# A change to a kernel

A Trainium2 kernel in raw Bass. Each change is traced through the code before it is run; then its result is given, and at the end why.

## The inputs

From the reference program:

~~~python
D_MODEL = 2048
BATCH = 1
SEQ = 256
DEPTH = 2
EPS = 1e-6
POOL_WINDOWS = (2, 4, 8, 16)
POOL_GROUPS = len(POOL_WINDOWS)
POOL_WIDTH = D_MODEL // 2
POOL_GC = POOL_WIDTH // POOL_GROUPS
DSA_HEADS = 16
DSA_HEAD_DIM = 64
DSA_WIDTH = DSA_HEADS * DSA_HEAD_DIM
IDX_HEADS = 16
IDX_DIM = 64
DSA_MAX_TOPK = 256
Q_BLOCK = 128
SWA_Q_HEADS = 32
SWA_KV_HEADS = 4
SWA_HEAD_DIM = 64
SWA_WIDTH = SWA_Q_HEADS * SWA_HEAD_DIM
WINDOW = 128
NUM_BUCKETS = 32
MAX_DISTANCE = 1024
BIAS_HEADS = 32
EVEN_SPLITS = (POOL_WIDTH, POOL_WIDTH,
               DSA_WIDTH, DSA_HEAD_DIM, DSA_HEAD_DIM,
               DSA_WIDTH,
               IDX_HEADS * IDX_DIM, IDX_DIM, IDX_HEADS)
EVEN_IN = sum(EVEN_SPLITS)
EVEN_OUT_IN = POOL_WIDTH + DSA_WIDTH
ODD_SPLITS = (SWA_WIDTH, SWA_KV_HEADS * SWA_HEAD_DIM, SWA_KV_HEADS * SWA_HEAD_DIM, SWA_WIDTH)
ODD_IN = sum(ODD_SPLITS)
DEPTH_2 = 1
N_HEADS = 8
HEAD_DIM = 128
ATTN_W = N_HEADS * HEAD_DIM
MOBA_BLOCK = 256
MOBA_TOPK = 3
LRU_CONV = 4
def setup_inputs(seed=0):
    out = dict(first_inputs(seed))
    for name, value in second_inputs(seed + 1).items():
        if name != "x":
            out[name + "_2"] = value
    return out
def setup_inputs(seed=0):
    import zlib
    import numpy as np
    out = dict(_drawn_inputs(seed))
    spreads = {}
    factors = {'even_norm': 2.721,
     'even_pool_scale': 5.976,
     'even_q_gain': 8.0,
     'even_k_gain': 8.0,
     'odd_norm': 8.0,
     'odd_q_gain': 8.0,
     'odd_k_gain': 8.0,
     'odd_sinks': 8.775,
     'norm_mix_g_2': 12.13,
     'gate_b_2': 30.915,
     'rel_table_2': 200.0,
     'lru_ba_2': 200.0,
     'lru_bx_2': 200.0,
     'norm_mlp_g_2': 110.139,
     'final_g_2': 21.78,
     'lru_conv_b_2': 64.0,
     'lru_lambda_2': 26.472,
     'w_attn_o_2': 7.786,
     'lru_conv_w_2': 8.0,
     'lru_wa_2': 8.0,
     'lru_wx_2': 8.0,
     'w_lru_o_2': 8.0}
    for name, (base, spread) in spreads.items():
        noise = np.random.default_rng([zlib.crc32(name.encode()), seed]).standard_normal(out[name].shape)
        drawn = base * np.exp(spread * noise) if base else spread * noise
        out[name] = jnp.asarray(drawn.astype(out[name].dtype))
    for name, factor in factors.items():
        out[name] = (out[name] * factor).astype(out[name].dtype)
    return out
~~~

## The kernel

This version passes the check below. Parts that the changes do not touch are left out, as marked.

~~~python
import math
from contextlib import ExitStack, contextmanager
import numpy as np
import concourse.bass as bass
from concourse import mybir
F32 = mybir.dt.float32
F32R = mybir.dt.float32r
ALU = mybir.AluOpType
ACT = mybir.ActivationFunctionType
AX_X = mybir.AxisListType.X
P = 128
T = 256
D = 2048
NT = D // P
HALF = NT // 2
UNIT = HALF * T
EPS = 1e-6
NEG = -1.0e30
SUB = 1024
AHEAD = 4
BLK = 4 * P
DSA_HEADS, SWA_HEADS, MOBA_HEADS = 16, 32, 8
HD = 64
MHD = 128
TOPK = 64
TAKEN = -3.0e38
FUTURE = -1.0e38
ROWS = 384
LN1P_TERMS = 11
POOL_WINDOWS = (2, 4, 8, 16)
L1_PROJ = 1 + 10
L1_BLOCKS = L1_PROJ + 2 + 4
L2_BLOCKS = L1_BLOCKS + 9 + 4
L3_BLOCKS = L2_BLOCKS + 16
MIX_BLOCK = L3_BLOCKS
L1_INDEX, L1_QUERIES, L1_ATTEND, L1_POOL = 16, 32, 48, 80
L2_ORDER = ("q0", "q1", "g0", "q2", "g1", "q3", "g2", "g3")
L2_SUMS = (10, 26, 40, 55)
L2_START = (11, 27, 42, 56)
L3_CONV, L3_GATES, L3_LRU, L3_SC = 28, 48, 59, 48
L1_OUT_TILES = (8, 9, 10, 11, 0, 1, 2, 3, 4, 5, 6, 7, 12, 13, 14, 15)
SMALL = {}
N_SMALL = 0
for _name, _n in (("g_even", NT), ("g_odd", NT), ("g_mix", NT), ("g_mlp", NT), ("g_final", NT),
                  ("pool_scale", HALF), ("dsa_q", 1), ("dsa_k", 1), ("swa_q", 1), ("swa_k", 1),
                  ("gate_b", 3 * NT), ("conv_w", 4 * HALF), ("conv_b", HALF), ("ba", HALF),
                  ("bx", HALF), ("lam", HALF), ("sc_w", 3 * HALF), ("sinks", SWA_HEADS)):
    SMALL[_name] = N_SMALL
    N_SMALL += _n
class Count:
    def __init__(self, sem):
        self.sem, self.base, self.i, self.step = sem, 0, None, 0
    @property
    def value(self):
        return self.base if self.i is None else self.i * self.step + self.base
    def add(self, n=1):
        self.base += n
        return self.value
@contextmanager
def loop(eng, n, steps):
    starts = [c.base for c, _ in steps]
    with eng.Fori(0, n) as i:
        for c, step in steps:
            c.i, c.step = i, step
        yield i
    for (c, step), start in zip(steps, starts):
        assert c.base == start + step, (c.sem, c.base - start, step)
        c.base, c.i = start + n * step, None
class Attention:
    def __init__(self, heads, hd, row0, at):
        self.heads, self.hd, self.row0, self.at = heads, hd, row0, at
        self.per = 512 // (4 * hd)
        self.units = [(g * self.per + c, qt, c == self.per - 1)
                      for g in range(heads // 4 // self.per) for qt in (1, 0) for c in range(self.per)]
    def banks(self, u):
        return [[0, 2], [1, 3]]
    def packs(self, u):
        blocks = [(h, kt) for h in range(4) for kt in range(self.units[u][1] + 1)]
        return [blocks[k:k + 4] for k in range(0, len(blocks), 4)]
    def n_banks(self, u):
        return sum(len(self.banks(v)) for v in range(u))
    def n_packs(self, u):
        return sum(len(self.packs(v)) for v in range(u))
    def n_flushes(self, u):
        return sum(last for *_, last in self.units[:u])
    def due(self, tick):
        return [(u, tick - at, (tick - at - 7 - self.units[u][1]) if self.units[u][2] else None)
                for u, at in enumerate(self.at) if 0 <= tick - at <= 12]
def index_banks(qt):
    n = 4 // (qt + 1)
    return [[h0 + 2 * m + odd for m in range(n)] for h0 in range(0, DSA_HEADS, 2 * n) for odd in range(2)]
DSA = Attention(DSA_HEADS, HD, 0, [L1_ATTEND + 2 + n for n in (0, 4, 8, 11, 14, 18, 22, 25)])
SWA = Attention(SWA_HEADS, HD, DSA_HEADS,
                [start + n for start in L2_START for n in ((0, 4, 8, 11) if start < L2_START[3] else (0, 3, 6, 8))])
MOBA = Attention(MOBA_HEADS, MHD, DSA_HEADS + SWA_HEADS, [5, 11, 17, 23])
BEFORE = {}
_u = _b = _p = _f = 0
for _a in (DSA, SWA, MOBA):
    BEFORE[_a] = (_u, _b, _p, _f)
    _n = len(_a.units)
    _u, _b, _p, _f = _u + _n, _b + _a.n_banks(_n), _p + _a.n_packs(_n), _f + _a.n_flushes(_n)
def build(nc, x_in, w_in, small_in_dram, tables_in, onehot_in, const_in, out):
    n_subs = w_in.shape[0]
    bias_rows = nc.dram_tensor("bias_rows", [DSA_HEADS + SWA_HEADS + MOBA_HEADS, P, ROWS + 1], F32,
# ... lines 105 to 107 left out
    def fixed(name, shape, dt=F32):
        t = nc.alloc_sbuf_tensor_at(name, shape, dt, offset=place[0])
        place[0] += -(-4 * int(np.prod(shape[1:])) // 32) * 32
        assert place[0] <= nc.sbuf_usable_end, (name, place[0])
        return t
    def view(name, shape, offset, dt=F32):
        return nc.alloc_sbuf_tensor_at(name, shape, dt, offset=offset)
    with ExitStack() as ctx:
        def sem(name):
            return ctx.enter_context(nc.semaphore(name))
        X = fixed("X", [P, NT, T])
        RAW = fixed("RAW", [P, AHEAD, SUB])
        WH = fixed("WH", [P, AHEAD, SUB], F32R)
        WL = fixed("WL", [P, AHEAD, SUB], F32R)
        HH = fixed("HH", [P, NT, T], F32R)
        HL = fixed("HL", [P, NT, T], F32R)
        g_at = place[0]
        GH = fixed("GH", [P, NT, T], F32R)
        GL = fixed("GL", [P, NT, T], F32R)
        s_at = place[0]
        S = fixed("S", [P, 8 * HALF, T])
# ... lines 129 to 133 left out
        SQACC = fixed("SQACC", [P, 2, T])
        SQTMP = fixed("SQTMP", [P, 2, T])
        pts_at = place[0]
        pts = fixed("pts", [P, 2, 512])
        TF = fixed("TF", [P, 512])
        o_sb = fixed("o_sb", [P, 512])
        rq_at = place[0]
        rq = fixed("rq", [P, 64])
# ... lines 142 to 145 left out
        sink_e = fixed("sink_e", [P, 2, 8])
        q_var = fixed("q_var", [P, 2, 16])
        gg = fixed("gg", [P, 2])
        def unit(k):
            return s_at + 4 * UNIT * k
        def gunit(k):
            return g_at + 4 * UNIT * k
        def col(name, k=0, n=1):
            a = SMALL[name] + k
            return small[:, a:a + n]
        TABS = view("TABS", [33, 96], unit(7) + 4 * 3 * ROWS)
        ONEHOT = view("ONEHOT", [33, 3, ROWS], unit(6))
        ROWS_SB = view("ROWS_SB", [32, 3, ROWS], unit(7))
        EA, EB, KT1, IKT = S[:, 40, :], S[:, 41, :], S[:, 42, :], S[:, 43, :]
        V1 = view("V1", [P, 2, P], unit(5) + 16 * T)
        IW = view("IW", [P, 2, P], unit(5) + 20 * T)
        SCORE = view("SCORE", [P, 384], unit(5) + 24 * T)
        TOP8 = view("TOP8", [P, 2, 8], unit(5) + 30 * T)
        INV = view("INV", [P, 4, 16], unit(5) + 30 * T + 64)
        RELU = view("RELU", [P, 2, 512], gunit(0))
# ... lines 166 to 168 left out
        WINDOW = [view(f"WINDOW{k}", [P, HALF, T], gunit(2 * k)) for k in range(2)]
# ... lines 170 to 177 left out
        SCH = view("SCH", [P, HALF, T], unit(5), F32R)
        SCL = view("SCL", [P, HALF, T], unit(6), F32R)
        XCH = view("XCH", [P, HALF, T], gunit(1), F32R)
        XCL = view("XCL", [P, HALF, T], gunit(3), F32R)
        LRU_I = view("LRU_I", [P, HALF, T], gunit(1))
        LRU_A = view("LRU_A", [P, HALF, T], gunit(3))
        LRU_A2 = view("LRU_A2", [P, HALF, T], pts_at)
        LRU_M = S[:, 24:32, :]
        XC = S[:, 56:64, :]
        SP8 = view("SP8", [P, 8, HALF], rq_at)
        MIX = S[:, 0:16, :]
        SG = S[:, 16:20, :]
        MT = S[:, 20:24, :]
        UT = S[:, 0:4, :]
        UU = S[:, 4:8, :]
        LAST_SQ = S[:, 8:12, :]
        LBUF = {a: view(f"L{n}", [P, 2, 4, T], o) for n, (a, o) in
                enumerate(((DSA, unit(7)), (SWA, unit(5)), (MOBA, gunit(1))))}
        BBUF = {a: view(f"B{n}", [P, 2, 4, T], o) for n, (a, o) in
                enumerate(((DSA, unit(6)), (SWA, unit(6)), (MOBA, unit(7))))}
        GP = ctx.enter_context(nc.psum_tensor("GP", [P, 2, 4, T], F32))
        LOG = ctx.enter_context(nc.psum_tensor("LOG", [P, 2, 512], F32))
        PT = ctx.enter_context(nc.psum_tensor("PT", [P, 4, P], F32))
        OP = ctx.enter_context(nc.psum_tensor("OP", [P, 512], F32))
        def gate_sums(gate, n):
            if gate == 0:
                return LOG[:, n // 2, (n % 2) * T:(n % 2 + 1) * T]
            return OP[:, (n % 2) * T:(n % 2 + 1) * T] if n >= 2 else PT[:, 2 * n:2 * n + 2, :].rearrange("p b q -> p (b q)")
        raw_full = [sem(f"raw_full{k}") for k in range(AHEAD)]
        hi_ready, lo_ready, subs_used = sem("hi_ready"), sem("lo_ready"), sem("subs_used")
        psum_free = sem("psum_free")
        consts_in = sem("consts_in")
        small_in, sq0_ready = sem("small_in"), sem("sq0_ready")
        x_in_sem = [sem(f"x_in{k}") for k in range(4)]
        hh_ready, hl_ready = sem("hh_ready"), sem("hl_ready")
        gh_ready, gl_ready = sem("gh_ready"), sem("gl_ready")
        sq_ready, ssq_done = sem("sq_ready"), sem("ssq_done")
        var_ready, std_ready = sem("var_ready"), sem("std_ready")
        gate_ready = sem("gate_ready")
        dve_step, pool_step, act_step = sem("dve_step"), sem("pool_step"), sem("act_step")
        consts_set = sem("consts_set")
        rows_done, rows_copied, rows_stored = sem("rows_done"), sem("rows_copied"), sem("rows_stored")
        bias_in = [sem("bias_in0"), sem("bias_in1")]
        idx_ready, idx_free, relu_used = sem("idx_ready"), sem("idx_free"), sem("relu_used")
        score_ready, score_causal = sem("score_ready"), sem("score_causal")
        log_ready, log_free = sem("log_ready"), sem("log_free")
        max_ready, p_ready = sem("max_ready"), sem("p_ready")
        pt_ready, pt_taken, pv_done = sem("pt_ready"), sem("pt_taken"), sem("pv_done")
        o_ready, ot_ready, ot_taken = sem("o_ready"), sem("ot_ready"), sem("ot_taken")
        out_ready, out_done = sem("out_ready"), sem("out_done")
        mix_ready, hidden_ready = sem("mix_ready"), sem("hidden_ready")
        q2_squared, q2_summed, q2_taken = sem("q2_squared"), sem("q2_summed"), sem("q2_taken")
        silu2 = sem("silu2")
        once = {n: sem(n) for n in (
            "va_transposed", "va_taken", "ksq1", "ksq1_summed", "q1_squared", "q1_summed",
            "dsa_operands", "silu1", "silu_pool", "pooled", "pooled_hi", "pooled_lo",
            "v2_transposed", "v2_taken", "ksq2", "ksq2_summed", "swa_operands",
            "v3_transposed0", "v3_transposed1", "v3_transposed2", "v3_transposed3",
            "v3_taken0", "v3_taken1", "v3_taken2", "v3_taken3",
            "sc_ready0", "sc_hi0", "sc_lo0", "sc_ready1", "sc_hi1", "sc_lo1", "xc_ready", "xc_hi", "xc_lo", "abs_lam", "exp_lam",
            "sp_ready", "lru_taken", "decays", "a_squared", "m2_ready", "mult_ready", "gelu_ready",
            "lru_ready", "last_squares")}
        block = ctx.enter_context(nc.Block())
        @block.sync
        def _(sp):
            for k in range(AHEAD):
                sp.dma_start(RAW[:, k, :], w_in[k]).then_inc(raw_full[k], 16)
            with sp.Fori(1, n_subs // AHEAD) as i:
                for k in range(AHEAD):
                    sp.wait_ge(lo_ready, AHEAD * i + (k + 1 - AHEAD))
                    sp.dma_start(RAW[:, k, :], w_in[AHEAD * i + k]).then_inc(raw_full[k], 16)
            for n in range(4):
                sp.wait_ge(out_ready, n + 1)
                sp.dma_start(out[:, 4 * n:4 * n + 4, :], S[:, 16 + 4 * n:20 + 4 * n, :]).then_inc(out_done, 16)
            sp.wait_ge(out_done, 64)
        @block.tensor
        def _(pe):
            sub, blk = Count(subs_used), Count(psum_free)
            pt_free = [None]
            def three(o, wh, wl, rh, rl, start, stop):
                pe.matmul(o, wh, rh, start=start, stop=False, skip_group_check=True)
                pe.matmul(o, wh, rl, start=False, stop=False, skip_group_check=True)
                return pe.matmul(o, wl, rh, start=False, stop=stop, skip_group_check=True)
            def take_sub():
                pe.wait_ge(lo_ready, sub.value + 1)
                return sub.base % AHEAD
            def open_block():
                if blk.base >= 2:
                    pe.wait_ge(psum_free, blk.value - 1)
                blk.add()
                return GP[:, (blk.base - 1) % 2]
            def gemm(RH, RL, nkt=NT, k0=0, kts=2, n_out=4, ready=None, tick=None):
                ps = open_block()
                for j in range(nkt // kts):
                    if ready is not None and (j * kts) % 4 == 0:
                        pe.wait_ge(ready[0], ready[1] + (j * kts) // 4 + 1)
                    slot = take_sub()
# ... lines 275 to 307 left out
            def gemms(n, RH, RL):
                with loop(pe, n, [(sub, 4 * AHEAD), (blk, 2)]):
                    for _ in range(2):
                        gemm(RH, RL)
            def ssq(n):
                pe.wait_ge(sq_ready, n + 1)
                pe.matmul(OP[:, 0:T], ones[:, :], SQACC[:, 0, :], start=True, stop=False)
                pe.matmul(OP[:, 0:T], ones[:, :], SQACC[:, 1, :], start=False, stop=True)\
                  .then_inc(ssq_done, 1)
            def transposes(src, wait, done, free):
                pe.wait_ge(*wait)
                if pt_free[0]:
                    pe.wait_ge(*pt_free[0])
                for b, ap in enumerate(src):
                    mm = pe.transpose(PT[:, b, :], ap, ident[:, :])
                mm.then_inc(done, 1)
                pt_free[0] = free
            def attend(a, tick, q_of, k_of, v_of):
                u0, bank0, pk0, f0 = BEFORE[a]
                L = LBUF[a]
                for u, d, flush in reversed(a.due(tick)):
                    chunk, qt, _ = a.units[u]
                    nk, packs = P * (qt + 1), a.packs(u)
                    bank, pk, fl = bank0 + a.n_banks(u), pk0 + a.n_packs(u), f0 + a.n_flushes(u)
                    if d == 0:
                        for heads in a.banks(u):
                            if bank >= 2:
                                pe.wait_ge(log_free, bank - 1)
                            for m, h in enumerate(heads):
                                mm = pe.matmul(LOG[:, bank % 2, m * nk:(m + 1) * nk],
                                               q_of(4 * chunk + h, qt), k_of(4 * chunk + h, nk),
                                               start=True, stop=True, skip_group_check=True)
                            mm.then_inc(log_ready, 1)
                            bank += 1
                    if d - 5 in range(len(packs)):
                        k = d - 5
                        transposes([L[:, u % 2, h, kt * P:(kt + 1) * P] for h, kt in packs[k]],
                                   (p_ready, u0 + u + 1), pt_ready, (pt_taken, pk + k + 1))
                    if d - 6 in range(len(packs)):
                        k = d - 6
                        pe.wait_ge(pt_taken, pk + k + 1)
                        if k == 0 and chunk % a.per == 0 and fl:
                            pe.wait_ge(o_ready, fl)
                        for b, (h, kt) in enumerate(packs[k]):
                            c = (4 * (chunk % a.per) + h) * a.hd
                            mm = pe.matmul(OP[:, c:c + a.hd], pts[:, (pk + k) % 2, b * P:(b + 1) * P],
                                           v_of(4 * chunk + h, kt), start=(c == 0 and kt == 0),
                                           stop=(kt == qt), skip_group_check=True)
                        mm.then_inc(pv_done, 1)
                    if flush == 2:
                        transposes([o_sb[:, b * P:(b + 1) * P] for b in range(4)],
                                   (o_ready, fl + 1), ot_ready, (ot_taken, fl + 1))
            def bias_tables():
                pe.wait_ge(consts_in, 16 * 4)
                pe.wait_ge(psum_free, 1)
                for k, o in enumerate((LOG[0:32, 0, 0:ROWS], LOG[0:32, 1, 0:ROWS], OP[0:32, 0:ROWS])):
                    mm = pe.matmul(o, TABS[0:33, 32 * k:32 * k + 32], ONEHOT[0:33, k, :], start=True, stop=True)
                mm.then_inc(rows_done, 1)
# ... lines 366 to 368 left out
            def half_rows(tile_of):
                return lambda h, qt: S[HD * (h % 2):HD * (h % 2) + HD, tile_of(h), qt * P:(qt + 1) * P]
            def index(n):
                if n == 0:
                    pe.wait_ge(psum_free, 3)
                if n >= 2:
                    pe.wait_ge(idx_free, n - 1)
                qt, heads = [(qt, heads) for qt in (1, 0) for heads in index_banks(qt)][n]
                nk = P * (qt + 1)
                for m, h in enumerate(heads):
                    r = slice(HD * (h % 2), HD * (h % 2) + HD)
                    mm = pe.matmul(LOG[:, n % 2, m * nk:(m + 1) * nk],
                                   S[r, h // 2, qt * P:(qt + 1) * P], IKT[r, 0:nk],
                                   start=True, stop=True, skip_group_check=True)
                mm.then_inc(idx_ready, 1)
            def tick1(n):
# ... lines 385 to 389 left out
                if n == 5:
                    pe.wait_ge(once["ksq1"], 1)
                    pe.wait_ge(rows_copied, 1)
                    pe.matmul(LOG[:, 0, 0:T], ones[0:HD, :], KSQ1[0:HD, :], start=True, stop=True)\
                      .then_inc(once["ksq1_summed"], 1)
                if n - L1_INDEX - 1 in range(12):
                    index(n - L1_INDEX - 1)
                if n == L1_QUERIES + 2:
                    pe.wait_ge(once["q1_squared"], 1)
# ... lines 399 to 404 left out
                    mm.then_inc(once["q1_summed"], 1)
                if n == DSA.at[0]:
                    pe.wait_ge(once["dsa_operands"], 1)
                attend(DSA, n, half_rows(lambda h: HALF + h // 2),
                       lambda h, nk: KT1[HD * (h % 2):HD * (h % 2) + HD, 0:nk],
                       lambda h, kt: V1[:, kt, HD:2 * HD])
            for b in range(10):
                gemm(HH, HL, tick=lambda j: tick1(8 * b + j))
# ... lines 413 to 429 left out
            gemms(1, GH, GL)
            gemm(HH, HL, ready=(hl_ready, 4))
            ssq(1)
            def tick2(n):
                if n == 3:
                    transposes([KV2[:, 2 + b % 2, (b // 2) * P:(b // 2 + 1) * P] for b in range(4)],
                               (psum_free, L1_BLOCKS + 1), once["v2_transposed"], (once["v2_taken"], 1))
                if n == 4:
                    pe.wait_ge(once["ksq2"], 1)
                    pe.wait_ge(log_free, BEFORE[SWA][1])
                    for a in range(2):
                        r = slice(HD * a, HD * a + HD)
                        mm = pe.matmul(LOG[r, 0, :].rearrange("p (a t) -> p a t", a=2), ones[r, 0:HD],
                                       KSQ2[r, :, :], start=True, stop=True, skip_group_check=True)
                    mm.then_inc(once["ksq2_summed"], 1)
                if n == SWA.at[0]:
                    pe.wait_ge(once["swa_operands"], 1)
                attend(SWA, n, half_rows(lambda h: h // 2),
                       lambda h, nk: K2[HD * (h % 2):HD * (h % 2) + HD, h // 8, 0:nk],
                       lambda h, kt: V2[:, kt, h // 16, HD * (h // 8 % 2):HD * (h // 8 % 2) + HD])
                if n in L2_SUMS:
                    j = L2_SUMS.index(n)
                    pe.wait_ge(q2_squared, j + 1)
                    pe.wait_ge(*pt_free[0])
                    for qt in range(2):
                        for t in range(4):
                            c = 8 * qt + 2 * t
                            mm = pe.matmul(PT[:, 0, c:c + 2], SQ2[:, t, qt * P:(qt + 1) * P], pair[:, :],
                                           start=True, stop=True, skip_group_check=True)
                    mm.then_inc(q2_summed, 1)
                    pt_free[0] = (q2_taken, j + 1)
            for b in range(8):
# ... lines 462 to 469 left out
            def tick3(n):
                if n < 4:
                    transposes([V3T[:, 4 * (n // 2) + t, (n % 2) * P:(n % 2 + 1) * P] for t in range(4)],
                               (psum_free, L2_BLOCKS + 2), once[f"v3_transposed{n}"], (once[f"v3_taken{n}"], 1))
                if n == MOBA.at[0]:
                    pe.wait_ge(psum_free, L2_BLOCKS + 6)
                attend(MOBA, n, lambda h, qt: S[:, h, qt * P:(qt + 1) * P],
                       lambda h, nk: S[:, HALF + h, 0:nk], lambda h, kt: V3[:, kt, h, :])
            def lru_gates(half):
# ... lines 479 to 524 left out
        def _(act):
# ... lines 526 to 528 left out
            rounds = [(sub, 16), (blk, 2)] + [(c, 16 * 4) for c in raw]
            def splits(n, tick=None):
                for j in range(n):
                    slot = sub.base % AHEAD
                    act.wait_ge(raw_full[slot], raw[slot].add(16))
                    if sub.i is not None or sub.base >= AHEAD:
                        act.wait_ge(subs_used, sub.value - (AHEAD - 1))
                    act.activation(WH[:, slot], RAW[:, slot], ACT.Copy).then_inc(hi_ready, 1)
                    sub.add()
                    if tick:
                        tick(j)
            def block_splits(tick=None):
                splits(8, tick)
                blk.add()
            def root(src, dst):
                act.wait_ge(var_ready, var.add())
                act.activation(dst, src, ACT.Sqrt).then_inc(std_ready, 1)
            def token_root():
                root(TF[:, 0:T], TF[:, T:])
            def h_hi(gain, t0, ready):
                act.wait_ge(*ready)
                for k in range(4):
                    ins = act.activation(HH[:, bass.ds(t0 + k, 1), :], X[:, bass.ds(t0 + k, 1), :], ACT.Copy,
                                         scale=small[:, bass.ds(t0 + (SMALL[gain] + k), 1)])
                ins.then_inc(hh_ready, 1)
            def paired_residual_blocks(gain, tick):
                splits(14, tick)
                for b in range(4):
                    if b:
                        splits(2 if b == 1 else 8)
                    blk.add()
                    h_hi(gain, 4 * b, (psum_free, blk.value))
            def residual_blocks(gain):
                with loop(act, 2, rounds) as i:
                    for b in range(2):
                        block_splits()
                        h_hi(gain, 8 * i + 4 * b, (psum_free, blk.value))
            def attend(a, tick):
                u0, _, pk0, f0 = BEFORE[a]
                L = LBUF[a]
                for u, d, flush in a.due(tick):
                    chunk, qt, _ = a.units[u]
                    pk, fl = pk0 + a.n_packs(u), f0 + a.n_flushes(u)
                    if d == 3:
                        nk = P * (qt + 1)
                        act.wait_ge(max_ready, u0 + u + 1)
                        c = 4 * (chunk % a.per)
                        if a is SWA:
                            act.activation(sink_e[:, fl % 2, c:c + 4], sink_d[:, u % 4, :], ACT.Exp)
                        for h in range(4):
                            ins = act.activation(L[:, u % 2, h, 0:nk], L[:, u % 2, h, 0:nk], ACT.Exp,
                                                 bias=neg_max[:, u % 4, h:h + 1],
                                                 accum_out=sums[:, fl % 2, c + h:c + h + 1])
                        ins.then_inc(p_ready, 1)
                    if d - 5 in range(len(a.packs(u))):
                        k = pk + d - 5
                        act.wait_ge(pt_ready, k + 1)
                        if k >= 2:
                            act.wait_ge(pv_done, k - 1)
                        act.activation(pts[:, k % 2, :].rearrange("p (b q) -> p b q", b=4), PT[:, :, :],
                                       ACT.Copy).then_inc(pt_taken, 1)
                    if flush == 3:
                        t0 = 4 * (a.n_flushes(u) // 2) + (HALF if a is DSA else 0)
                        act.wait_ge(ot_taken, fl + 1)
                        act.activation(GH[:, t0:t0 + 4, qt * P:(qt + 1) * P],
                                       TF[:, :].rearrange("p (b q) -> p b q", b=4), ACT.Copy).then_inc(gh_ready, 1)
# ... lines 595 to 611 left out
            def tick1(n):
                if n == 2:
                    act.wait_ge(psum_free, 1)
                    act.activation(KSQ1[0:HD, :], EA[0:HD, :], ACT.Square).then_inc(once["ksq1"], 1)
                if n == 6:
                    root(TF[:, 0:T], TF[:, T:])
# ... lines 618 to 628 left out
                if n == L1_ATTEND + 16:
                    act.wait_ge(psum_free, 9)
                    act.activation(S[:, 16:24, :], S[:, 16:24, :], ACT.Silu).then_inc(once["silu1"], 1)
                attend(DSA, n)
                if n == L1_POOL - 5:
                    act.wait_ge(once["pooled"], 1)
# ... lines 635 to 648 left out
            paired_residual_blocks("g_odd", lambda j: tick1(L1_POOL + 2 + j))
            block_splits()
            token_root()
            def tick2(n):
                if n == 2:
                    act.wait_ge(psum_free, L1_BLOCKS + 1)
                    act.activation(KSQ2[:, :, :], KV2[:, 0:2, :], ACT.Square).then_inc(once["ksq2"], 1)
                if n == 5:
                    root(TF[:, :].rearrange("p (a t) -> p a t", a=2), o_sb[:, :].rearrange("p (a t) -> p a t", a=2))
                if n + 2 in L2_SUMS:
                    j = L2_SUMS.index(n + 2)
                    act.wait_ge(psum_free, L1_BLOCKS + 2 + L2_ORDER.index(f"q{j}"))
                    if j:
                        act.wait_ge(q2_summed, j)
                    act.activation(SQ2[:, :, :], S[:, 4 * j:4 * j + 4, :], ACT.Square).then_inc(q2_squared, 1)
                if n in (24, 40, 56, 64):
                    act.wait_ge(psum_free, L1_BLOCKS + 1 + n // 8)
                    j = int(L2_ORDER[n // 8 - 1][1])
                    g = S[:, 16 + 4 * j:20 + 4 * j, :]
                    act.activation(g, g, ACT.Silu).then_inc(silu2, 1)
                attend(SWA, n)
                if n - 1 in L2_SUMS:
                    root(q_var[:, 0, :], q_var[:, 1, :])
            for b in range(8):
                block_splits(lambda j: tick2(8 * b + j))
            paired_residual_blocks("g_mix", lambda j: tick2(64 + j))
            block_splits()
            token_root()
            block_splits()
            with loop(act, 2, rounds):
                for _ in range(2):
                    block_splits()
            def lru_sigmoids(gate, half):
                dst, b = ((LRU_M, "ba"), (LRU_I, "bx"))[gate]
                for n in range(4):
                    t = 4 * half + n
                    ins = act.activation(dst[:, t, :], gate_sums(gate, n), ACT.Sigmoid, bias=col(b, t))
                return ins
            def sc_hi(half):
                act.wait_ge(once[f"sc_ready{half}"], 1)
                t = slice(4 * half, 4 * half + 4)
                act.activation(SCH[:, t, :], S[:, 48 + 4 * half:52 + 4 * half, :], ACT.Copy)\
                   .then_inc(once[f"sc_hi{half}"], 1)
            def tick3(n):
                attend(MOBA, n)
                if n == L3_CONV + 16:
                    act.wait_ge(once["xc_ready"], 1)
# ... lines 696 to 760 left out
            def hidden_hi(t0):
                act.wait_ge(hidden_ready, hidden.add())
                act.activation(GH[:, bass.ds(t0, 4), :], UU, ACT.Copy).then_inc(gh_ready, 1)
# ... lines 764 to 786 left out
        def _(dve):
# ... lines 788 to 790 left out
            rounds = [(sub, 16), (used, 16), (blk, 2)]
            def splits(n, tick=None):
                for j in range(n):
                    slot = sub.base % AHEAD
                    dve.wait_ge(hi_ready, sub.value + 1)
                    dve.tensor_tensor(WL[:, slot], RAW[:, slot], WH[:, slot].bitcast(F32), ALU.subtract)\
                       .then_inc(lo_ready, 1)
                    sub.add()
                    if tick:
                        tick(j)
            def step(ins):
                ins.then_inc(dve_step, 1)
                dve.wait_ge(dve_step, steps_n.add())
            def block_done(n=8):
                dve.wait_ge(subs_used, used.add(n))
                blk.add()
                return GP[:, (blk.base - 1) % 2]
            def rs_of(n):
                return rs[:, None, :].to_broadcast([P, n, T])
            def times_rs(dst):
                ps = block_done()
                for k in (0, 2):
                    ins = dve.tensor_tensor(dst(k), ps[:, k:k + 2], rs_of(2), ALU.mult)
                ins.then_inc(psum_free, 1)
            def variance(src, n, var, ready):
                dve.wait_ge(*ready)
                return dve.tensor_scalar(var, src, 1.0 / n, EPS, ALU.mult, ALU.add).then_inc(var_ready, 1)
            def rsqrt_of(var, tmp, y):
                dve.wait_ge(std_ready, std.add())
                step(dve.reciprocal(y, tmp))
                step(dve.tensor_tensor(tmp, y, y, ALU.mult))
                step(dve.tensor_tensor(tmp, tmp, var, ALU.mult))
                step(dve.tensor_scalar(tmp, tmp, -0.5, 1.5, ALU.mult, ALU.add))
                step(dve.tensor_tensor(y, y, tmp, ALU.mult))
            def rsqrt(src, n, var, tmp, y, ready):
                variance(src, n, var, ready)
                rsqrt_of(var, tmp, y)
            def token_norm(n):
                rsqrt(OP[:, 0:T], D, TF[:, 0:T], TF[:, T:], rs[:, :], (ssq_done, n + 1))
            def h_lo(gain, t0):
                dve.wait_ge(hh_ready, hh.add())
                for k in range(4):
                    s = bass.ds(t0 + k, 1)
                    ins = dve.scalar_tensor_tensor(out=HL[:, s, :], in0=X[:, s, :],
                                                   scalar=small[:, bass.ds(t0 + (SMALL[gain] + k), 1)],
                                                   in1=HH[:, s, :].bitcast(F32), op0=ALU.mult, op1=ALU.subtract)
                ins.then_inc(hl_ready, 1)
            def g_lo(dst, src, hi):
                dve.wait_ge(gh_ready, gh.add())
                dve.tensor_tensor(dst, src, hi.bitcast(F32), ALU.subtract).then_inc(gl_ready, 1)
            def add_residual(t0, subs=8):
                ps = block_done(subs)
                for k in (0, 2):
                    s = bass.ds(t0 + k, 2)
                    ins = dve.tensor_tensor(X[:, s, :], ps[:, k:k + 2], X[:, s, :], ALU.add)
                ins.then_inc(psum_free, 1)
            def paired_residual_blocks(gain, tick):
                splits(14, tick)
                for b in range(4):
                    if b:
                        splits(2 if b == 1 else 8)
                    add_residual(4 * b, (14, 2, 8, 8)[b])
                    h_lo(gain, 4 * b)
            def residual_blocks(gain):
                with loop(dve, 2, rounds + [(hh, 2)]) as i:
                    for b in range(2):
                        splits(8)
                        add_residual(8 * i + 4 * b)
                        h_lo(gain, 8 * i + 4 * b)
            def attend(a, tick, scale, gate=True, mask=None):
                u0, bank0, pk0, f0 = BEFORE[a]
                L, B = LBUF[a], BBUF[a]
# ... lines 863 to 938 left out
            def scores(n):
                qt, heads = [(qt, heads) for qt in (1, 0) for heads in index_banks(qt)][n]
                nk, at = P * (qt + 1), 0 if qt else T
                score = SCORE[:, at:at + nk]
                dve.wait_ge(idx_free, n + 1)
                for m, h in enumerate(heads):
                    w = IW[:, qt, HD + h:HD + h + 1]
                    relu = RELU[:, n % 2, m * nk:(m + 1) * nk]
                    if h == 0:
                        step(dve.tensor_scalar(score, relu, w, None, ALU.mult))
                    else:
                        step(dve.scalar_tensor_tensor(out=score, in0=relu, scalar=w, in1=score,
                                                      op0=ALU.mult, op1=ALU.add))
                dve.sem_inc(relu_used, 1)
            def tick1(n):
                if n == 3:
# ... lines 955 to 957 left out
                if n == 4:
                    dve.wait_ge(once["va_transposed"], 1)
                    dve.tensor_copy(V1[:, :, :], PT[:, 0:2, :])
                    dve.tensor_scalar(IW[:, :, :], PT[:, 2:4, :], DSA_HEADS ** -0.5 * HD ** -0.5, None, ALU.mult)\
                       .then_inc(once["va_taken"], 1)
                if n == 6:
                    rsqrt(LOG[:, 0, 0:T], HD, TF[:, 0:T], TF[:, T:], RK1[:, :], (once["ksq1_summed"], 1))
                    for a in range(2):
                        ins = dve.scalar_tensor_tensor(out=KT1[HD * a:HD * a + HD, :], in0=EA[0:HD, :],
                                                       scalar=gg[0:HD, 0:1], in1=RK1[0:HD, :], op0=ALU.mult,
                                                       op1=ALU.mult)
                    step(ins)
# ... lines 970 to 972 left out
                if n == L1_INDEX + 14:
                    dve.sem_inc(score_ready, 1)
                if n == L1_QUERIES + 4:
                    rsqrt(LOG[:, 1, 0:32], HD, TF[:, 0:32], TF[:, T:T + 32], rq[:, 0:32], (once["q1_summed"], 1))
                    step(dve.tensor_scalar(rq[:, 0:32], rq[:, 0:32], HD ** -0.5, None, ALU.mult))
                if n - L1_QUERIES in range(TOPK // 4):
                    if n == L1_QUERIES:
# ... lines 980 to 984 left out
                if n == L1_ATTEND:
                    step(dve.tensor_scalar(SCORE[:, :], SCORE[:, :], 0.5 * (TAKEN + FUTURE), NEG, ALU.is_gt,
                                           ALU.mult))
                    dve.sem_inc(once["dsa_operands"], 1)
                if n == DSA.at[1] + 10:
                    dve.wait_ge(once["silu1"], 1)
                attend(DSA, n, lambda h, qt: rq[:, 16 * qt + h:16 * qt + h + 1],
                       mask=lambda qt: SCORE[:, 0:T] if qt else SCORE[:, T:])
                if n == L1_POOL - 4:
# ... lines 994 to 1009 left out
                t = slice(4 * half, 4 * half + 4)
                g_lo(GL[:, t, :], S[:, 24 + 4 * half:28 + 4 * half, :], GH[:, t, :])
            paired_residual_blocks("g_odd", lambda j: tick1(L1_POOL + 2 + j))
            splits(8)
            token_norm(1)
            times_rs(lambda k: KV2[:, k:k + 2, :])
            def tick2(n):
                if n == 3:
                    dve.wait_ge(once["v2_transposed"], 1)
                    dve.tensor_copy(V2[:, :, :, :].rearrange("p a b c -> p (a b) c"), PT[:, :, :])\
                       .then_inc(once["v2_taken"], 1)
                if n == 5:
                    rsqrt(LOG[:, 0, :].rearrange("p (a t) -> p a t", a=2), HD,
                          TF[:, :].rearrange("p (a t) -> p a t", a=2),
                          o_sb[:, :].rearrange("p (a t) -> p a t", a=2), RK2[:, :, :], (once["ksq2_summed"], 1))
                if n - 6 in range(4):
                    k = n - 6
                    r = slice(HD * (k % 2), HD * (k % 2) + HD)
                    for a in range(2):
                        step(dve.scalar_tensor_tensor(out=K2[HD * a:HD * a + HD, k, :], in0=KV2[r, k // 2, :],
                                                      scalar=gg[r, 1:2], in1=RK2[r, k // 2, :], op0=ALU.mult,
                                                      op1=ALU.mult))
                    if k == 3:
                        dve.sem_inc(once["swa_operands"], 1)
                for j in range(4):
                    if n == SWA.at[4 * j + 1] + 10:
                        dve.wait_ge(silu2, j + 1)
                if n - 2 in L2_SUMS:
                    j = L2_SUMS.index(n - 2)
                    y = rq[:, 16 * j:16 * j + 16]
                    rsqrt_of(q_var[:, 0, :], q_var[:, 1, :], y)
                    step(dve.tensor_scalar(y, y, HD ** -0.5, None, ALU.mult))
                attend(SWA, n, lambda h, qt: rq[:, 16 * (h // 8) + 8 * qt + h % 8:16 * (h // 8) + 8 * qt + h % 8 + 1])
                if n - 1 in L2_SUMS:
                    j = L2_SUMS.index(n - 1)
                    variance(PT[:, 0, 0:16], HD, q_var[:, 0, :], (q2_summed, j + 1))
                    dve.wait_ge(var_ready, std.base + 1)
                    dve.sem_inc(q2_taken, 1)
            for b in range(8):
                splits(8, lambda j: tick2(8 * b + j))
                t0 = 4 * int(L2_ORDER[b][1]) + (NT if L2_ORDER[b][0] == "g" else 0)
                times_rs(lambda k: S[:, t0 + k:t0 + k + 2, :])
            paired_residual_blocks("g_mix", lambda j: tick2(64 + j))
            for b in range(2):
                splits(8)
                if b == 0:
                    token_norm(2)
                times_rs(lambda k: V3T[:, 4 * b + k:4 * b + k + 2, :])
            with loop(dve, 2, rounds) as i:
                for b in range(2):
                    splits(8)
                    times_rs(lambda k: S[:, bass.ds(8 * i + (4 * b + k), 2), :])
            def taps(dst, src, t, name, n, bias=None):
                w = col(name, HALF * (n - 1) + t)
                if bias is None:
                    ins = dve.tensor_scalar(dst, src, w, None, ALU.mult)
                else:
                    ins = dve.tensor_scalar(dst, src, w, col(bias, t), ALU.mult, ALU.add)
                for d in range(1, n):
                    step(ins)
                    ins = dve.scalar_tensor_tensor(out=dst[:, d:], in0=src[:, 0:T - d],
                                                   scalar=col(name, HALF * (n - 1 - d) + t),
                                                   in1=dst[:, d:], op0=ALU.mult, op1=ALU.add)
                return ins
            def short_conv(t):
                step(dve.tensor_tensor(S[:, 40 + t, :], S[:, 40 + t, :], S[:, 48 + t, :], ALU.mult))
                taps(S[:, 48 + t, :], S[:, 40 + t, :], t, "sc_w", 3)
            def sc_product(half):
                t = slice(48 + 4 * half, 52 + 4 * half)
                dve.wait_ge(psum_free, L3_BLOCKS - 1 + half)
                dve.tensor_tensor(S[:, t, :], S[:, t, :], S[:, 16 + 4 * half:20 + 4 * half, :], ALU.mult)\
                   .then_inc(once[f"sc_ready{half}"], 1)
            def sc_lo(half):
                dve.wait_ge(once[f"sc_hi{half}"], 1)
                t = slice(4 * half, 4 * half + 4)
                dve.tensor_tensor(SCL[:, t, :], S[:, 48 + 4 * half:52 + 4 * half, :], SCH[:, t, :].bitcast(F32),
                                  ALU.subtract).then_inc(once[f"sc_lo{half}"], 1)
            def softplus():
                dve.wait_ge(once["exp_lam"], 1)
                e, y, y2, acc = SP8[:, 1, :], SP8[:, 2, :], SP8[:, 3, :], SP8[:, 4, :]
                step(dve.tensor_scalar(y, e, 2.0, None, ALU.add))
                step(dve.reciprocal(y2, y))
                step(dve.tensor_tensor(y, e, y2, ALU.mult))
                step(dve.tensor_tensor(y2, y, y, ALU.mult))
                step(dve.tensor_scalar(acc, y2, 1.0 / (2 * LN1P_TERMS + 1), None, ALU.mult))
                for k in range(LN1P_TERMS - 1, 0, -1):
                    step(dve.scalar_tensor_tensor(out=acc, in0=acc, scalar=1.0 / (2 * k + 1), in1=y2,
# ... lines 1097 to 1099 left out
                step(dve.scalar_tensor_tensor(out=acc, in0=acc, scalar=2.0, in1=y, op0=ALU.mult, op1=ALU.add))
                dve.tensor_scalar(SP8[:, 6, :], acc, -8.0, None, ALU.mult)
                dve.tensor_scalar(SP8[:, 7, :], acc, 8.0, None, ALU.mult).then_inc(once["sp_ready"], 1)
            lam = col("lam", 0, HALF)
            def tick3(n):
                if n < 4:
                    dve.wait_ge(once[f"v3_transposed{n}"], 1)
                    dve.tensor_copy(V3[:, n % 2, 4 * (n // 2):4 * (n // 2) + 4, :], PT[:, :, :])\
                       .then_inc(once[f"v3_taken{n}"], 1)
                attend(MOBA, n, lambda h, qt: MHD ** -0.5, gate=False)
                k = n - L3_CONV
                if k in range(0, 16, 2):
# ... lines 1112 to 1182 left out
            def hidden(t0):
                times_rs(lambda k: UT[:, k:k + 2, :])
                dve.wait_ge(psum_free, blk.value)
                dve.scalar_tensor_tensor(out=UU, in0=UT, scalar=0.0, in1=UT, op0=ALU.max, op1=ALU.mult)\
                   .then_inc(hidden_ready, 1)
                g_lo(GL[:, bass.ds(t0, 4), :], UU, GH[:, bass.ds(t0, 4), :])
# ... lines 1189 to 1218 left out
            def step(ins):
                ins.then_inc(pool_step, 1)
                pool.wait_ge(pool_step, steps_n.add())
# ... lines 1222 to 1234 left out
            def load_biases(a, chunks):
                for chunk in chunks:
                    gc = a.row0 // 4 + chunk
                    if chunk >= 2:
                        u = a.units.index((chunk - 2, 0, (chunk - 2) % a.per == a.per - 1))
                        pool.wait_ge(log_free, BEFORE[a][1] + a.n_banks(u + 1))
                    elif BEFORE[a][1]:
                        pool.wait_ge(log_free, BEFORE[a][1])
                    src = bass.AP(bias_rows, (a.row0 + 4 * chunk) * bias_head + P - 1,
                                  [[ROWS, P], [bias_head, 4], [1, T]])
                    pool.dma_start(BBUF[a][:, gc % 2], src).then_inc(bias_in[gc % 2], 16)
# ... lines 1246 to 1251 left out
            def store_biases(chunks):
                for gc in chunks:
                    pool.wait_ge(subs_used, 10 + 3 * gc)
                    a = MOBA if 4 * gc >= MOBA.row0 else SWA if 4 * gc >= SWA.row0 else DSA
                    r = slice(4 * gc - a.row0, 4 * gc - a.row0 + 4)
                    pool.dma_start(bias_rows.ap()[4 * gc:4 * gc + 4, :, 0:ROWS],
                                   ROWS_SB[r, (DSA, SWA, MOBA).index(a), None, :].to_broadcast([4, P, ROWS]))\
                        .then_inc(rows_stored, 16)
# ... lines 1260 to 1291 left out
def buckets(max_distance):
    n = np.arange(T)
    large = 16 + (np.log(np.maximum(n, 1).astype(np.float32) / np.float32(16))
                  / np.float32(math.log(max_distance / 16)) * np.float32(16)).astype(np.int32)
    return np.where(n < 16, n, np.minimum(large, 31))
def shape_constants():
# ... lines 1298 to 1310 left out
    return onehot, const
def blocks(w, cols, tiles=None):
    w = w[:, cols]
    k, n = w.shape
    w = w.reshape(k // P, P, n)
    if tiles:
        w = w[list(tiles)]
    w = w.reshape(k // (2 * P), 2, P, n // BLK, BLK).transpose(3, 0, 2, 1, 4)
    return w.reshape(-1, P, SUB)
def paired(subs):
    order = [*range(6), *range(8, 14), 6, 7, 14, 15, *range(16, len(subs))]
    return subs[order]
# ... lines 1323 to 1352 left out
def tiles(v):
    return np.asarray(v, np.float32).reshape(-1, P).T
def kernel(**a):
# ... lines 1356 to 1358 left out
    twice = lambda v: np.tile(np.asarray(v, np.float32).reshape(HD, 1), (2, 1))
# ... lines 1360 to 1376 left out
    ins = [nc.dram_tensor(n, v.shape, F32, kind="ExternalInput").ap() for n, v in arrays.items()]
    out = nc.dram_tensor("y_dram", [P, NT, T], F32, kind="ExternalOutput").ap()
# ... lines 1379 to 1383 left out
~~~

## The check

Each version is built for the chip and then run in the instruction-level simulator with its race detector on. The run must end, and the outputs must be finite and agree with the reference within bounds. A version can fail by a data race, a semaphore race, a deadlock, NaN or inf, wrong values, a read of memory that it has not written, or a refusal by the build. The simulator fills memory that was never written with NaN and refuses most reads of bytes that still belong to an earlier tile. The race detector takes semaphore waits and drains, with what follows from them, as order. Queue order serves between TensorE's matmuls and transposes, except in the row-tile case below; on another engine it does not order a compute instruction's write after an earlier compute instruction's read, whatever the distance. It also counts as data races, when nothing orders them, two engines on one PSUM bank and 32-partition quadrant, reads included; two matmuls from different row tiles of one tiling mode into one bank and quadrant; and two Pool instructions in which different Q7 cores both read or both write the same 16 partitions, the cores being counted from each operand's start partition. A wait on an engine's compute instruction covers its earlier compute instructions. Most reads of SBUF or PSUM bytes last written under another tensor's name are refused, padding included.

## Change 1, to the kernel above

~~~diff
--- before.py
+++ after.py
@@ -35,8 +35,8 @@
 MIX_BLOCK = L3_BLOCKS
 L1_INDEX, L1_QUERIES, L1_ATTEND, L1_POOL = 16, 32, 48, 80
 L2_ORDER = ("q0", "q1", "g0", "q2", "g1", "q3", "g2", "g3")
-L2_SUMS = (10, 26, 40, 55)
-L2_START = (11, 27, 42, 56)
+L2_SUMS = (10, 24, 40, 53)
+L2_START = (13, 27, 43, 56)
 L3_CONV, L3_GATES, L3_LRU, L3_SC = 28, 48, 59, 48
 L1_OUT_TILES = (8, 9, 10, 11, 0, 1, 2, 3, 4, 5, 6, 7, 12, 13, 14, 15)
 SMALL = {}
@@ -227,11 +227,11 @@
         out_ready, out_done = sem("out_ready"), sem("out_done")
         mix_ready, hidden_ready = sem("mix_ready"), sem("hidden_ready")
         q2_squared, q2_summed, q2_taken = sem("q2_squared"), sem("q2_summed"), sem("q2_taken")
-        silu2 = sem("silu2")
+        silu2, kv_head_ready = sem("silu2"), sem("kv_head_ready")
         once = {n: sem(n) for n in (
             "va_transposed", "va_taken", "ksq1", "ksq1_summed", "q1_squared", "q1_summed",
             "dsa_operands", "silu1", "silu_pool", "pooled", "pooled_hi", "pooled_lo",
-            "v2_transposed", "v2_taken", "ksq2", "ksq2_summed", "swa_operands",
+            "v2_transposed", "v2_taken", "ksq2", "ksq2_summed",
             "v3_transposed0", "v3_transposed1", "v3_transposed2", "v3_transposed3",
             "v3_taken0", "v3_taken1", "v3_taken2", "v3_taken3",
             "sc_ready0", "sc_hi0", "sc_lo0", "sc_ready1", "sc_hi1", "sc_lo1", "xc_ready", "xc_hi", "xc_lo", "abs_lam", "exp_lam",
@@ -442,8 +442,8 @@
                         mm = pe.matmul(LOG[r, 0, :].rearrange("p (a t) -> p a t", a=2), ones[r, 0:HD],
                                        KSQ2[r, :, :], start=True, stop=True, skip_group_check=True)
                     mm.then_inc(once["ksq2_summed"], 1)
-                if n == SWA.at[0]:
-                    pe.wait_ge(once["swa_operands"], 1)
+                if n in L2_START:
+                    pe.wait_ge(kv_head_ready, L2_START.index(n) + 1)
                 attend(SWA, n, half_rows(lambda h: h // 2),
                        lambda h, nk: K2[HD * (h % 2):HD * (h % 2) + HD, h // 8, 0:nk],
                        lambda h, kt: V2[:, kt, h // 16, HD * (h // 8 % 2):HD * (h // 8 % 2) + HD])
@@ -661,12 +661,12 @@
                     if j:
                         act.wait_ge(q2_summed, j)
                     act.activation(SQ2[:, :, :], S[:, 4 * j:4 * j + 4, :], ACT.Square).then_inc(q2_squared, 1)
-                if n in (24, 40, 56, 64):
+                attend(SWA, n)
+                if n in (25, 41, 57, 65):
                     act.wait_ge(psum_free, L1_BLOCKS + 1 + n // 8)
                     j = int(L2_ORDER[n // 8 - 1][1])
                     g = S[:, 16 + 4 * j:20 + 4 * j, :]
                     act.activation(g, g, ACT.Silu).then_inc(silu2, 1)
-                attend(SWA, n)
                 if n - 1 in L2_SUMS:
                     root(q_var[:, 0, :], q_var[:, 1, :])
             for b in range(8):
@@ -1022,29 +1022,28 @@
                     rsqrt(LOG[:, 0, :].rearrange("p (a t) -> p a t", a=2), HD,
                           TF[:, :].rearrange("p (a t) -> p a t", a=2),
                           o_sb[:, :].rearrange("p (a t) -> p a t", a=2), RK2[:, :, :], (once["ksq2_summed"], 1))
-                if n - 6 in range(4):
-                    k = n - 6
+                if n in (6, 9, 12, 13):
+                    k = (6, 9, 12, 13).index(n)
                     r = slice(HD * (k % 2), HD * (k % 2) + HD)
                     for a in range(2):
                         step(dve.scalar_tensor_tensor(out=K2[HD * a:HD * a + HD, k, :], in0=KV2[r, k // 2, :],
                                                       scalar=gg[r, 1:2], in1=RK2[r, k // 2, :], op0=ALU.mult,
                                                       op1=ALU.mult))
-                    if k == 3:
-                        dve.sem_inc(once["swa_operands"], 1)
+                    dve.sem_inc(kv_head_ready, 1)
                 for j in range(4):
                     if n == SWA.at[4 * j + 1] + 10:
                         dve.wait_ge(silu2, j + 1)
-                if n - 2 in L2_SUMS:
-                    j = L2_SUMS.index(n - 2)
-                    y = rq[:, 16 * j:16 * j + 16]
-                    rsqrt_of(q_var[:, 0, :], q_var[:, 1, :], y)
-                    step(dve.tensor_scalar(y, y, HD ** -0.5, None, ALU.mult))
                 attend(SWA, n, lambda h, qt: rq[:, 16 * (h // 8) + 8 * qt + h % 8:16 * (h // 8) + 8 * qt + h % 8 + 1])
                 if n - 1 in L2_SUMS:
                     j = L2_SUMS.index(n - 1)
                     variance(PT[:, 0, 0:16], HD, q_var[:, 0, :], (q2_summed, j + 1))
                     dve.wait_ge(var_ready, std.base + 1)
                     dve.sem_inc(q2_taken, 1)
+                if n - 2 in L2_SUMS:
+                    j = L2_SUMS.index(n - 2)
+                    y = rq[:, 16 * j:16 * j + 16]
+                    rsqrt_of(q_var[:, 0, :], q_var[:, 1, :], y)
+                    step(dve.tensor_scalar(y, y, HD ** -0.5, None, ALU.mult))
             for b in range(8):
                 splits(8, lambda j: tick2(8 * b + j))
                 t0 = 4 * int(L2_ORDER[b][1]) + (NT if L2_ORDER[b][0] == "g" else 0)
~~~

### Trace

1. The diff, hunk by hunk.
 - `L2_SUMS` goes from (10, 26, 40, 55) to (10, 24, 40, 53) and `L2_START` from (11, 27, 42, 56) to (13, 27, 43, 56). This moves `SWA.at` and touches PT, LOG, OP, `LBUF`, `rq`, `q_var` and SQ2.
 - Semaphore `kv_head_ready` is added and `swa_operands` removed.
 - The PE wait at `SWA.at[0]` becomes a wait at each start.
 - ACT Silu moves from ticks 24, 40, 56, 64 to 25, 41, 57, 65, after `attend`.
 - DVE K2 writes move from ticks 6 to 9 to ticks 6, 9, 12, 13, each with an increment.
 - DVE `rsqrt_of` for `rq` moves behind `attend` and the variance block.

2. The new ticks. `SWA` has per = 2 and 16 units in the order qt 1, 1, 0, 0 per group. `at` = 13, 17, 21, 24; 27, 31, 35, 38; 43, 47, 51, 54; 56, 59, 62, 64. The last flush 3 is at 64 + 7 + 3 = 74, inside `tick2(64 + j)`, j up to 13.

3. `kv_head_ready`. DVE runs `dve.sem_inc(kv_head_ready, 1)` after two `step` calls, each waiting for completion. The values are 1, 2, 3, 4 at ticks 6, 9, 12, 13. PE waits `L2_START.index(n) + 1`: 1 at 13, 2 at 27, 3 at 43, 4 at 56. Group g uses chunks 2g and 2g+1, so heads 8g to 8g+7, and `h // 8` = g: exactly the head waited for. The tick-13 write goes to K2 index 3 while PE reads index 0, so the bytes differ. One engine increments, in order. The first wait also covers the tick-5 LOG read by `rsqrt`, which precedes it on DVE.

4. Are KV2 and RK2 still intact at ticks 12 and 13? Their placement is left out. SQ2 is first written by ACT at tick 8, as before; the old K2 writes at tick 8 read index 1 of KV2 and RK2 with nothing ordering them against that, so an overlap there would already have raced. ACT writes `pts` from tick 18 and GH from tick 28. DVE writes `rq` at 12 and logits no earlier than 13, each K2 read having been waited for. `times_rs` for q1 comes after tick 15. No printed write lands on them between 9 and 13.

5. `rq`. Writes now end at ticks 12, 26, 42, 55; the units start at 13, 27, 43, 56. The old code wrote at 12, 28 and 57, before `attend`, for starts 11, 27 and 56, so DVE first uses `rq` no earlier than d = 1. The new writes precede even d = 0. Each group has its own 16 columns.
 The variance block (sum + 1) and `rsqrt_of` (sum + 2) never fall on one tick, so swapping them leaves the `var_ready` and `std_ready` order unchanged.

6. SQ2 and the sums. ACT squares at 8, 22, 38, 51. q0 to q3 are stored after DVE ticks 7, 15, 31, 47, and the `psum_free` wait covers each. From the second group on, SQ2 reuse waits `q2_summed` at j.
 PE sums at 24 wait for the pack transposed at 23; at 53 for the pack at 53, which ACT takes at its own tick 53 without needing a later PE tick. The sums then set `pt_free[0] = (q2_taken, j + 1)`.

7. Can `q2_taken` deadlock? DVE increments it at 11, 25, 41, 54, after `attend`. PE transposes for packs fall at 18, 19, 22, 23, 26, 29, 32, 33, 36, 37, 40, 43, 48, 49, 52, 53, 56, 59, 61, 62, 64, 65, 67, 69; flush 2 at 27, 33, 41, 47, 57, 63, 69, 73. Only tick 41 coincides. There PE waits for an increment behind DVE's `attend(41)`. The old schedule has the same pair, sum at 40 and unit at 31, and the same DVE order. As that version ends, DVE's `attend` cannot wait for `ot_ready` at flush 2. No new cycle.

8. Tighter gaps between groups: 24 to 27 was 5 and is 3; 54 to 56 was 3 and is 2.
 - L slots `u % 2`: unit 2 is transposed at 26, and unit 4 starts at 27 with DVE writes no earlier than that. Unit 10 is transposed at 56, unit 12 starts at 56. Unit 11 is transposed at 59, unit 13 starts at 59. The old unit 13 to 15 reuse (transposes 64 and 65, start 64) was tighter.
 - LOG: a gap of 2 already exists at 62 to 64, with `log_free` guarding.
 - OP: unit 12's first PV at 62 waits `o_ready` for unit 11, whose flush 1 is 62. In the old group 3, unit 14's PV at 68 met unit 13's flush 1 at 68, the same slack.
 - Tick 33 has unit 4's second pack and unit 3's flush 2. `reversed(a.due(tick))` issues the pack first; ACT takes it at tick 33, then PT is free. Tick 69 already had such a pair.
 - `o_sb` and TF: consecutive flush 2 ticks remain at least 4 apart.

9. Silu indices. 25, 41, 57, 65 floor-divided by 8 give 3, 5, 7, 8, as 24, 40, 56, 64 did, so the gates and the `psum_free` values match. The DVE waits on `silu2` are at `SWA.at[4j+1] + 10` = 27, 41, 57, 69.

10. Do ticks 41 and 57 lock up? DVE waits for `silu2` before its `attend`, and ACT now increments it after its own `attend` of that tick.
 ACT at 41 has unit 5 (d = 10, flush 2: nothing), unit 6 (d = 6, qt 0 with one pack: nothing) and unit 7 (at 38, d = 3): `act.wait_ge(max_ready, u0 + u + 1)`. Tick 57 has unit 9 at d = 10, unit 10 at d = 6, unit 11 at d = 3 and unit 12 at d = 1, so again only `max_ready`.
 If DVE raised `max_ready` at d = 3, both would wait forever; at d = 1 or 2 it is already in. The DVE `attend` is left out. What prints is that logits are ready at d = 0, `rq` is needed from about d = 1, and ACT consumes the maximum at d = 3. That fits d = 1 or 2, but does not prove it.

11. Other orders around Silu. At 41 and 57 ACT's earlier split needs `subs_used` from PE subs four back, whose ticks precede the stall. At 25 and 65 Silu is two and four ticks ahead of the DVE wait. Silu rewrites a gate tile no other engine reads before that wait, so no race opens.

12. Weighing. Heads, sums, `rq`, PT, LOG, L and OP all close. The riskiest new order is ACT `attend(41)` before Silu against DVE's `silu2` wait; it closes if `max_ready` is raised before d = 3, which the stage spacing favours. A deadlock there is the only open fault, so the forecast is a pass.

Verdict before the run: it passes the check (chance of passing: 80 in 100).

### Result

The version passed the check.

## Why change 1 passed

A near version read memory that it had not written, or went out of bounds:

~~~text
RuntimeError: Attempt to read data for sbuf tensor KV2_92 (id: 49) accessed memory that's potentially conflicting with
  - L1_107 (line 114, 
~~~

From that version to this one:

~~~diff
--- before.py
+++ after.py
@@ -1023,6 +1023,6 @@
                           TF[:, :].rearrange("p (a t) -> p a t", a=2),
                           o_sb[:, :].rearrange("p (a t) -> p a t", a=2), RK2[:, :, :], (once["ksq2_summed"], 1))
-                if n in (6, 16, 18, 22):
-                    k = (6, 16, 18, 22).index(n)
+                if n in (6, 9, 12, 13):
+                    k = (6, 9, 12, 13).index(n)
                     r = slice(HD * (k % 2), HD * (k % 2) + HD)
                     for a in range(2):
~~~

The tightest place is the late reading of `KV2`. The near version's message says that a read of `KV2` met bytes conflicting with `L1`. The name `L{n}` in `LBUF` makes L1 the SWA logit buffer, viewed at `unit(5)`; the line placing `KV2` is left out, so the overlap comes from the message.

The near version wrote K2 at ticks 6, 16, 18 and 22. With `L2_START` beginning at 13, SWA unit 0 starts at tick 13 and ACT exponentiates its logits in L1 at tick 16 (d = 3). The later K2 writes therefore took `KV2` from bytes that likely already held logits. The message does not say which of the six reads, two at each of those three ticks, was refused.

The only lines that differ now give `if n in (6, 9, 12, 13):`. Even the tick-13 reads stand above `attend(SWA, n, ...)` in DVE's `tick2`, and `step` makes DVE wait for each to complete. No SWA unit is due before tick 13, so all `KV2` reads finish before DVE can issue a logit write.

The deciding rule, from the check's own statement, is that most reads of SBUF or PSUM bytes last written under another tensor's name are refused. On a chip the near version would likely build keys from logits (not run).

The trace in hindsight. The forecast was right. Step 4 decided it: it asked whether KV2 was intact at 12 and 13, and answered with "logits no earlier than 13, each K2 read having been waited for". It did not name L1 as the buffer over KV2, since that placement is left out, and step 12 ranked the Silu wait as the riskier place instead. Steps 5, 7, 8, 10 and 11 lean on the left-out DVE `attend`. The pass settles step 10's open doubt for the simulator: no lock-up at ticks 41 and 57. It does not show at which d `max_ready` rises. The message settles that KV2 and L1 conflict.

To carry over. When a change spreads preparation steps into a pipeline's running ticks, check that the last read of each source precedes the first write of any buffer placed over its bytes, including the order of blocks within the same tick.
